# A change to a kernel

A Trainium2 kernel in Tile. Each change is traced through the code before it is run; then its result is given, and at the end why.

## The inputs

From the reference program:

~~~python
D_MODEL = 1024
BATCH = 1
SEQ = 512
DEPTH = 2
CHUNK = 64
EPS = 1e-6
HEAD_DIM = 64
H_A = D_MODEL // (2 * HEAD_DIM)
A_PREV_CHUNKS = 8
MAX_REL_DIST = 256
H_B = D_MODEL // (2 * HEAD_DIM)
H_B_KV = H_B // 4
B_WINDOW = 128
B_PREV_CHUNKS = B_WINDOW // CHUNK
ATTN_PROJ = 3 * H_A * HEAD_DIM + H_B * HEAD_DIM + 2 * H_B_KV * HEAD_DIM
D_INNER = 2 * D_MODEL
SSM_HEAD_DIM = 64
SSM_HEADS = D_INNER // SSM_HEAD_DIM
SSM_GROUPS = 4
SSM_STATE = 128
SSM_CONV = 4
SSD_CHUNK = 64
SSM_CONV_CH = D_INNER + 2 * SSM_GROUPS * SSM_STATE
SSM_PROJ = D_INNER + SSM_CONV_CH + SSM_HEADS
D_FF = ((8 * D_MODEL // 3 + 127) // 128) * 128
FFN_CONV = 3
kernel_name = "chunk_causal_hybrid_attn_ssd_convffn"
_drawn_inputs = setup_inputs
def setup_inputs(seed: int = 0) -> dict:
    key = jax.random.key(seed)
    ks = jax.random.split(key, 24)
    n_even, n_odd = (DEPTH + 1) // 2, DEPTH // 2
    nrm = lambda k, shape, scale: jax.random.normal(k, shape, jnp.float32) * scale
    dt0 = jnp.exp(jax.random.uniform(ks[15], (n_odd, SSM_HEADS), jnp.float32,
                                     np.log(1e-3), np.log(1e-1)))
    return {
        "x": nrm(ks[0], (BATCH, SEQ, D_MODEL), 1.0),
        "norm_mix": 1.0 + nrm(ks[1], (DEPTH, D_MODEL), 0.05),
        "norm_ffn": 1.0 + nrm(ks[2], (DEPTH, D_MODEL), 0.05),
        "attn_w_in": nrm(ks[3], (n_even, D_MODEL, ATTN_PROJ), D_MODEL ** -0.5),
        "attn_w_out": nrm(ks[4], (n_even, (H_A + H_B) * HEAD_DIM, D_MODEL), ((H_A + H_B) * HEAD_DIM) ** -0.5),
        "relpos_table": nrm(ks[5], (n_even, H_A, 2 * MAX_REL_DIST + 1), 0.2),
        "q_norm_a": 1.0 + nrm(ks[6], (n_even, HEAD_DIM), 0.05),
        "k_norm_a": 1.0 + nrm(ks[7], (n_even, HEAD_DIM), 0.05),
        "q_norm_b": 1.0 + nrm(ks[8], (n_even, HEAD_DIM), 0.05),
        "k_norm_b": 1.0 + nrm(ks[9], (n_even, HEAD_DIM), 0.05),
        "sinks": nrm(ks[10], (n_even, H_B), 0.5),
        "ssm_w_in": nrm(ks[11], (n_odd, D_MODEL, SSM_PROJ), D_MODEL ** -0.5),
        "ssm_conv_w": nrm(ks[12], (n_odd, SSM_CONV, SSM_CONV_CH), SSM_CONV ** -0.5),
        "ssm_conv_b": nrm(ks[13], (n_odd, SSM_CONV_CH), 0.02),
        "ssm_dt_bias": dt0 + jnp.log(-jnp.expm1(-dt0)),
        "ssm_a_log": jnp.log(jax.random.uniform(ks[14], (n_odd, SSM_HEADS), jnp.float32, 1.0, 16.0)),
        "ssm_d": 1.0 + nrm(ks[16], (n_odd, SSM_HEADS), 0.1),
        "ssm_norm": 1.0 + nrm(ks[17], (n_odd, D_INNER), 0.05),
        "ssm_w_out": nrm(ks[18], (n_odd, D_INNER, D_MODEL), D_INNER ** -0.5),
        "ffn_w_in": nrm(ks[19], (DEPTH, D_MODEL, 2 * D_FF), D_MODEL ** -0.5),
        "ffn_conv_w": nrm(ks[20], (DEPTH, FFN_CONV, D_FF), FFN_CONV ** -0.5),
        "ffn_conv_b": nrm(ks[21], (DEPTH, D_FF), 0.02),
        "ffn_w_out": nrm(ks[22], (DEPTH, D_FF, D_MODEL), D_FF ** -0.5),
    }
def setup_inputs(seed=0):
    import zlib
    import numpy as np
    out = dict(_drawn_inputs(seed))
    spreads = {}
    factors = {'q_norm_a': 8.0,
     'k_norm_a': 8.0,
     'q_norm_b': 5.695,
     'k_norm_b': 4.854,
     'sinks': 3.01,
     'ssm_conv_b': 2.855,
     'ffn_conv_b': 3.706,
     'relpos_table': 3.413}
    for name, (base, spread) in spreads.items():
        noise = np.random.default_rng([zlib.crc32(name.encode()), seed]).standard_normal(out[name].shape)
        drawn = base * np.exp(spread * noise) if base else spread * noise
        out[name] = __import__('jax').numpy.asarray(drawn.astype(out[name].dtype))
    for name, factor in factors.items():
        out[name] = (out[name] * factor).astype(out[name].dtype)
    return out
~~~

## The kernel

This version passes the check below. Parts that the changes do not touch are left out, as marked.

~~~python
from contextlib import ExitStack
from itertools import islice
import concourse.bass as bass
import concourse.tile as tile
from concourse import mybir
from concourse._compat import with_exitstack
F32 = mybir.dt.float32
F32R = mybir.dt.float32r
I32 = mybir.dt.int32
AF = mybir.ActivationFunctionType
ALU = mybir.AluOpType
AX = mybir.AxisListType
P = 128
S = 512
NT = S // P
KD = 8
NF = 22
FPARTS = ((0, 8), (8, 16), (16, 22))
EPS = 1e-6
NEG = -1e30
C_NM = (0, 8)
C_NF = (16, 24)
C_FW = (32, 32 + 88)
C_SW = 208
C_SNW = 328
C_SD = 344
C_QK = 360
C_DTB = 364
C_ALOG = 365
C_SINK = 366
NPAR = 374
BUFS = {"s": 54, "d": 6, "c": 14}
WBUFS = (3, 4, 4)
PSBUFS = (4, 3, 1)
LEAD = (10, 8, 8, 16, 30.0, 28.0)
EARLY = 5
GATES = 1
LATE = 1
BACK = 5
WARM = 14
@with_exitstack
def trunk(ctx: ExitStack, tc: tile.TileContext, xin, w_ai, w_av, w_ao_b, w_ao_a, relp, w_dt, w_si, w_so,
          w_fi, w_fo_a, w_fo_b, par, cst, out):
    nc = tc.nc
    con = ctx.enter_context(tc.tile_pool(name="con", bufs=1))
    sp = ctx.enter_context(tc.tile_pool(name="sp", bufs=1))
    wp = ctx.enter_context(tc.tile_pool(name="wp", bufs=4))
    sm = ctx.enter_context(tc.tile_pool(name="sm", bufs=12))
    dp = ctx.enter_context(tc.tile_pool(name="dp", bufs=1, space=bass.MemoryType.DRAM))
    ps = ctx.enter_context(tc.tile_pool(name="ps", bufs=1, space=bass.MemoryType.PSUM))
    ps2 = ctx.enter_context(tc.tile_pool(name="ps2", bufs=PSBUFS[2], space=bass.MemoryType.PSUM))
    uid = [0]
    def nm(s):
        uid[0] += 1
        return f"{s}{uid[0]}"
    def slot(dt=F32, tag="s"):
        return sp.tile([P, S], dt, tag=tag, bufs=BUFS[tag], name=nm(tag))
    def dslot():
        return slot(tag="d")
    def cslot():
        return slot(tag="c")
    def mmps():
        return ps.tile([P, S], F32, tag="mm", bufs=PSBUFS[0], name=nm("mm"))
    def axps():
        return ps.tile([P, S], F32, tag="ax", bufs=PSBUFS[1], name=nm("ax"))
    def pops():
        return ps2.tile([P, S], F32, tag="po", name=nm("po"))
    def small(n):
        return sm.tile([P, 32], F32, tag="sm", name=nm("sm"))[:, :n]
    X = [None] * KD
    pt = con.tile([P, NPAR], F32, name="pt")
    pg = con.tile([P, KD], F32, name="pg")
    x0 = slot(tag="c")
    nc.scalar.dma_start(pg, par[:, C_NM[0]:C_NM[0] + KD])
    for i in range(2):
        nc.scalar.dma_start(x0[:, i * 256:(i + 1) * 256], xin[0, :, i * 256:(i + 1) * 256])
    ident = con.tile([P, P], F32, name="ident")
    tri = con.tile([P, P], F32, name="tri")
    ones = con.tile([P, P], F32, name="ones")
    nc.vector.memset(ones, 1.0)
    def parameters():
        nc.sync.dma_start(ident, cst[:, 0:P])
        nc.sync.dma_start(pt[:, KD:], par[:, KD:])
        nc.gpsimd.tensor_scalar(pt[:, C_FW[0]:C_SNW], pt[:, C_FW[0]:C_SNW], 0.5, None, ALU.mult)
        nc.gpsimd.tensor_scalar(pt[:, C_QK:C_QK + 1], pt[:, C_QK:C_QK + 1], 0.125, None, ALU.mult)
        nc.gpsimd.tensor_scalar(pt[:, C_QK + 2:C_QK + 3], pt[:, C_QK + 2:C_QK + 3], 0.125, None, ALU.mult)
    def col(c):
        return pt[:, c:c + 1] if c >= KD else pg[:, c:c + 1]
    def warm(n):
        acc = axps()[:, :P]
        for i in range(n):
            nc.tensor.matmul(acc, ones, ones, start=i == 0, stop=i == n - 1)
    warm(WARM)
    def wload(src, n=1024, pieces=1):
        raw = wp.tile([P, 1024], F32, tag="wr", bufs=WBUFS[0], name=nm("wr"))
        h = wp.tile([P, 1024], F32R, tag="wh", bufs=WBUFS[1], name=nm("wh"))
        lo = wp.tile([P, 1024], F32R, tag="wl", bufs=WBUFS[2], name=nm("wl"))
        split = wsplit(src, raw, h, lo, n, pieces)
        if pieces > 1:
            return (h, lo), split
        next(split)
        return h, lo
    def wsplit(src, raw, h, lo, n, pieces):
        w = n // pieces
        for i in range(pieces):
            cs = slice(i * w, (i + 1) * w)
            nc.sync.dma_start(raw[:, cs], src[:, cs])
            nc.scalar.copy(h[:, cs], raw[:, cs])
            nc.vector.tensor_tensor(lo[:, cs], raw[:, cs], h[:, cs].bitcast(F32), ALU.subtract)
            yield
    def mm3(dst, quads, start=True, stop=True):
        seq = [(q[0], q[2]) for q in quads] + [(q[1], q[2]) for q in quads] + [(q[0], q[3]) for q in quads]
        n = len(seq)
        for i, (a, b) in enumerate(seq):
            nc.tensor.matmul(dst, a, b, start=start and i == 0, stop=stop and i == n - 1)
    def split_scaled(src, g, h, lo):
        nc.scalar.activation(h, src, AF.Copy, scale=g)
        remainder(src, g, h, lo)
    def remainder(src, g, h, lo):
        nc.vector.scalar_tensor_tensor(lo, src, g, h.bitcast(F32), ALU.mult, ALU.subtract)
    def rsqrt(v, n):
        y, t = small(n), small(n)
        yi = y.bitcast(I32)
        nc.vector.tensor_scalar(yi, v.bitcast(I32), 1, None, ALU.logical_shift_right)
        nc.vector.tensor_scalar(yi, yi, -1, 0x5F3759DF, ALU.mult, ALU.add)
        for i in range(3):
            nc.vector.tensor_tensor(t, y, y, ALU.mult)
            nc.vector.scalar_tensor_tensor(t, t, -0.5, v, ALU.mult, ALU.mult)
            nc.vector.scalar_tensor_tensor(y, t, 1.5, y, ALU.add, ALU.mult)
        return y
    class Sq:
        def __init__(self, n, pool):
            self.acc, self.i, self.n, self.pool = None, 0, n, pool
        def add(self, src):
            sq = dslot()
            nc.scalar.activation(sq, src, AF.Square)
            self.i += 1
            if self.acc is None:
                self.acc = sq
            else:
                eng = nc.gpsimd if self.pool == "adds" and self.i < self.n else nc.vector
                dst = dslot()
                eng.tensor_tensor(dst, self.acc, sq, ALU.add)
                self.acc = dst
        def rstd(self, n):
            tp = axps()
            for t in range(NT):
                nc.tensor.transpose(tp[:, t * P:(t + 1) * P], self.acc[:, t * P:(t + 1) * P], ident)
            ss = small(NT)
            nc.vector.tensor_reduce(ss, tp.rearrange("p (t c) -> p t c", t=NT), AX.X, ALU.add)
            v = small(NT)
            nc.vector.tensor_scalar(v, ss, 1.0 / n, EPS, ALU.mult, ALU.add)
            return rsqrt(v, NT)
        def rows(self, r):
            bp = axps()
            for t in range(NT):
                nc.tensor.transpose(bp[:, t * P:(t + 1) * P], r[:, t:t + 1].to_broadcast([P, P]), ident)
            R = slot()
            nc.scalar.copy(R, bp)
            return R
    class Operand:
        def __init__(self, g0, pool="adds"):
            self.g0, self.h, self.l, self.sq = g0, [None] * KD, [None] * KD, Sq(KD, pool)
            self.due, self.unsquared = [], []
        def take(self, k, late=0, back=0):
            g, h, lo = col(self.g0 + k), slot(F32R), slot(F32R)
            self.h[k], self.l[k] = h, lo
            nc.scalar.activation(h, X[k], AF.Copy, scale=g)
            self.unsquared.append(X[k])
            self.due.append((X[k], g, h, lo))
            while len(self.due) > (late if k < KD - 1 else 0):
                remainder(*self.due.pop(0))
            self.squares(back)
        def squares(self, back=0):
            while len(self.unsquared) > back:
                self.sq.add(self.unsquared.pop(0))
        def put(self, k, x):
            self.h[k], self.l[k] = slot(F32R), slot(F32R)
            n = 2 if k == 0 else 1
            for i in range(n):
                cs = slice(i * S // n, (i + 1) * S // n)
                split_scaled(x[:, cs], col(self.g0 + k), self.h[k][:, cs], self.l[k][:, cs])
            self.due.append(x)
            while len(self.due) > (1 if k < KD - 1 else 0):
                self.sq.add(self.due.pop(0))
    def accumulate(m, acc, nxt=None, late=0, back=0):
        nc.vector.tensor_tensor(X[m], X[m], acc, ALU.add)
        if nxt is not None:
            nxt.take(m, late, back)
    def weave(a, ta, b, tb, lead=0.0):
        pa, pb = 0.0, -lead
        da = db = False
        while not (da and db):
            if not da and (db or pa / ta <= pb / tb):
                c = next(a, None)
                da = c is None
                pa += c or 0.0
            else:
                c = next(b, None)
                db = c is None
                pb += c or 0.0
    def chain(*gens):
        for g in gens:
            yield from g
    def attention(op, nxt, first):
        r = con.tile([P, NT], F32, name="ra")
        r2 = con.tile([P, NT], F32, name="ra2")
        def token_scales():
            nc.vector.tensor_copy(r, op.sq.rstd(1024))
            nc.vector.scalar_tensor_tensor(r2, r, 1.0 / 64, r, ALU.mult, ALU.mult)
        nsink = con.tile([P, 8], F32, name="nsink")
        dist = con.tile([P, 256], F32, name="dist")
        def constants():
            parameters()
            nc.gpsimd.tensor_scalar(nsink, pt[:, C_SINK:C_SINK + 8], -1.0, None, ALU.mult)
            nc.sync.dma_start(dist, cst[:, 2 * P:2 * P + 256])
            nc.sync.dma_start(tri, cst[:, P:2 * P])
        def head_scales(ss, nh):
            n = NT * nh
            v = small(n)
            ex = lambda a: a.unsqueeze(2).to_broadcast([P, NT, nh])
            w3 = lambda a: a.rearrange("p (t h) -> p t h", t=NT)
            nc.vector.tensor_tensor(w3(v), w3(ss), ex(r2), ALU.mult)
            nc.vector.tensor_scalar(v, v, EPS, None, ALU.add)
            f = rsqrt(v, n)
            nc.vector.tensor_tensor(w3(f), w3(f), ex(r), ALU.mult)
            return f
        HALF = (slice(0, 64), slice(64, P))
        def queries(qn, c0, g):
            res = []
            for b in range(2):
                tp = axps()
                for t in range(NT):
                    nc.tensor.transpose(tp[:, t * P:(t + 1) * P], qn[t][:, c0 + b * P:c0 + (b + 1) * P], ident)
                for i in range(2):
                    q = slot(F32R)
                    own, other = HALF[i], HALF[1 - i]
                    nc.scalar.activation(q[own, :], tp[own, :], AF.Copy, scale=g[own, :])
                    nc.vector.scalar_tensor_tensor(q[other, :], tp[own, :], g[own, :], q[own, :].bitcast(F32),
                                                   ALU.mult, ALU.subtract)
                    res.append(q)
            return res
        def keys(kn, n, g):
            hi, lo = [], []
            for h in range(n):
                tp = axps()
                for t in range(NT):
                    nc.tensor.transpose(tp[:, t * P:(t + 1) * P], kn[t][:, h * P:(h + 1) * P], ident)
                kh, kl = slot(F32R), slot(F32R)
                nc.scalar.activation(kh, tp, AF.Copy, scale=g)
                nc.vector.scalar_tensor_tensor(kl, tp, g, kh.bitcast(F32), ALU.mult, ALU.subtract)
                hi.append(kh)
                lo.append(kl)
            return hi, lo
        def project(wsrc, width, evict, mid):
            us = [mmps()[:, :width] for _ in range(NT)]
            w = None
            per = 1024 // width
            for k in range(KD):
                if k % per == 0:
                    w = wsrc(k // per)
                wh, wl = (a[:, (k % per) * width:(k % per + 1) * width] for a in w(k % per))
                for t in range(NT):
                    ts = slice(t * P, (t + 1) * P)
                    seq = ((op.h[k][:, ts], wh), (op.l[k][:, ts], wh), (op.h[k][:, ts], wl))
                    for i, (a, b) in enumerate(seq):
                        nc.tensor.matmul(us[t], a, b, start=k == 0 and i == 0, stop=k == KD - 1 and i == 2)
                    if k == KD - 1:
                        evict(t, us[t])
                mid(k)
                yield 0.34 * width / 64
        def whole(grp):
            def get(i):
                w = wload(w_ai[grp, i] if grp < 4 else w_av[i])
                return lambda _: w
            return get
        def scores(q, kh, kl, p, k0, width, bias, init, st, n):
            sc = axps()[:, :width]
            ts, ks = slice(p * P, (p + 1) * P), slice(k0, k0 + width)
            nc.tensor.matmul(sc, q[:, ts], kh[:, ks], start=True, stop=False)
            nc.tensor.matmul(sc, q[:, ts], kl[:, ks], start=False, stop=True)
            e = cslot()[:, :width]
            nc.vector.tensor_tensor_reduce(e, sc, bias, -1.0, init, ALU.add, ALU.min, st[:, n:n + 1])
            nc.scalar.activation(e, e, AF.Exp, bias=st[:, n:n + 1], scale=-1.0, accum_out=st[:, 8 + n:9 + n])
            return e
        def flip(e, width):
            tp = axps()[:, :width]
            for b in range(width // P):
                nc.tensor.transpose(tp[:, b * P:(b + 1) * P], e[:, b * P:(b + 1) * P], ident)
            pT = cslot()[:, :width]
            nc.scalar.copy(pT, tp)
            return pT
        def totals(st, sink):
            if sink is not None:
                x = small(8)
                v = lambda a: a.rearrange("q (i p) -> q i p", i=2)
                nc.vector.tensor_tensor(v(x), v(st[:, 0:8]), sink.unsqueeze(2).to_broadcast([P, 2, NT]), ALU.add)
                nc.scalar.activation(x, x, AF.Exp)
                nc.vector.tensor_tensor(st[:, 8:16], st[:, 8:16], x, ALU.add)
# ... lines 300 to 302 left out
            for i in range(2):
                nc.scalar.copy(wide.rearrange("q (p i d) -> q p i d", p=NT, i=2)[:, :, i, :],
                               rec[:, i * NT:(i + 1) * NT].unsqueeze(2).to_broadcast([P, NT, 64]))
            bp = axps()
            for p in range(NT):
                nc.tensor.transpose(bp[:, p * P:(p + 1) * P], wide[:, p * P:(p + 1) * P], ident)
            R = dslot()
            nc.scalar.copy(R, bp)
            return R
        def finish_pair(po, R):
            t = dslot()
            nc.vector.tensor_tensor(t, po, R, ALU.mult)
            h = slot(F32R)
            lo = slot(F32R)
            nc.scalar.copy(h, t)
            nc.vector.tensor_tensor(lo, t, h.bitcast(F32), ALU.subtract)
            return h, lo
        def pv(po, units, p, kts, vap):
            n = len(kts)
            for j, kt in enumerate(kts):
                for i in range(2):
                    nc.tensor.matmul(po[i * 64:(i + 1) * 64, p * P:(p + 1) * P], vap(i, kt),
                                     units[i][:, j * P:(j + 1) * P], start=j == 0, stop=j == n - 1)
        def heads(outs, score_fn, span, vap, sink_fn):
# ... lines 327 to 329 left out
            for x in range(n + 2):
# ... lines 331 to 336 left out
                if 0 <= x - 1 < n:
                    j, p = units[x - 1]
                    fl[x - 1] = [flip(e, span(p)[1] * P) for e in es.pop(x - 1)]
                    if p == NT - 1:
                        R[j] = totals(st[j], sink_fn(j))
                    yield 1.0
                if x - 2 >= 0:
                    j, p = units[x - 2]
                    if p == 0:
                        po = pops()
                    k0, w = span(p)
                    pv(po, fl.pop(x - 2), p, range(k0, k0 + w), lambda i, kt: vap(j, i, kt))
                    if p == NT - 1:
                        outs.append(finish_pair(po, R[j]))
                    yield 1.0
        def heads_b(outs, q, k, vs, half):
            bias = {}
            def score(j, i, p, st):
                h = half * 4 + j * 2 + i
                if p == 0:
                    bias[i] = cslot()[:, :256]
                    nc.gpsimd.tensor_scalar(bias[i], dist, -(2.0 ** -(h + 1)), None, ALU.mult)
                k0, n = span(p)
                return scores(q[2 * j + i], k[0][half], k[1][half], p, k0 * P, n * P, bias[i][:, 256 - n * P:],
                              nsink[:, h:h + 1], st, i * NT + p)
            def span(p):
                return max(0, p - 1), min(2, p + 1)
            c0 = C_SINK + half * 4
            return heads(outs, score, span, lambda j, i, kt: vs[kt][:, half * 64:(half + 1) * 64],
                         lambda j: pt[:, c0 + 2 * j:c0 + 2 * j + 2])
        def heads_a(outs, q, k, vs, half):
            bias = {}
            def score(j, i, p, st):
                h = half * 4 + j * 2 + i
                if p == 0:
                    bias[i] = cslot()
                    nc.sync.dma_start(bias[i], relp[h])
                    nc.gpsimd.memset(bias[i][0:64, 448:512], NEG)
                n = (p + 1) * P
                return scores(q[2 * j + i], k[0][2 * j + i], k[1][2 * j + i], p, 0, n, bias[i][:, S - n:], 1e30,
                              st, i * NT + p)
            return heads(outs, score, lambda p: (0, p + 1),
                         lambda j, i, kt: vs[kt][:, (j * 2 + i) * 64:(j * 2 + i + 1) * 64], lambda j: None)
        def out_part(w_src, nk, per, o, last):
            for c in range(KD // per):
                wh, wl = wload(w_src[c])
                for mi in range(per):
                    m = c * per + mi
                    acc = mmps()
                    quads = []
                    for k in range(nk):
                        s0 = k * per * P + mi * P
                        quads.append((wh[:, s0:s0 + P], wl[:, s0:s0 + P], o[k][0], o[k][1]))
                    mm3(acc, quads)
                    accumulate(m, acc, nxt if last else None, LATE, BACK)
                    yield 0.65 * nk
        def v_tiles(vs, n):
            return [vs[t * n // S][:, t * n % S:t * n % S + n] for t in range(NT)]
        def parts(grps):
            late = [None]
            def turn_late():
                if late[0] is not None:
                    late[0]()
                    late[0] = None
            for grp, (nh, nv, turns) in enumerate(grps):
                width = nh * 64 + nv
                raw, vs = [None] * NT, []
                ss = small(nh * NT) if nh else None
                def v_copy(t, src):
                    per = S // nv
                    if t % per == 0:
                        vs.append(slot())
                    nc.scalar.activation(vs[-1][:, t % per * nv:(t % per + 1) * nv], src, AF.Copy, scale=r[:, t:t + 1])
                def evict(t, u):
                    if nh:
                        keep = width if grp == 0 else nh * 64
                        raw[t] = dslot()
                        nc.scalar.copy(raw[t][:, :keep], u[:, :keep])
                    if nv and grp:
                        v_copy(t, u[:, nh * 64:])
                def mid(k):
                    if k == 1 and nh:
                        turn_late()
                yield from project(first if grp == 0 else whole(grp), width, evict, mid)
                if not nh:
                    turn_late()
                if grp == 0:
                    token_scales()
                for t in range(NT if nh else 0):
                    sq = cslot()[:, :nh * 64]
                    nc.scalar.activation(sq, raw[t][:, :nh * 64], AF.Square)
                    nc.vector.tensor_reduce(ss[:, t * nh:(t + 1) * nh], sq.rearrange("p (h d) -> p h d", h=nh),
                                            AX.X, ALU.add)
                if nv and grp == 0:
                    for t in range(NT):
                        v_copy(t, raw[t][:, nh * 64:])
                twice = [None] * NT
                if nh:
                    f = head_scales(ss, nh)
                    nk = sum(n for _, name, _, n, _ in turns if name == "k")
                    nq = nh - nk
                    for t in range(NT):
                        w = raw[t][:, :nh * 64].rearrange("p (h d) -> p h d", h=nh)
                        ft = f[:, nh * t:nh * t + nh].unsqueeze(2)
                        if nk:
                            twice[t] = cslot()
                            nc.vector.tensor_tensor(
                                twice[t][:, :nk * P].rearrange("p (h e d) -> p h e d", h=nk, e=2),
                                w[:, nq:, :].unsqueeze(2).to_broadcast([P, nk, 2, 64]),
                                ft[:, nq:, :].unsqueeze(3).to_broadcast([P, nk, 2, 64]), ALU.mult)
                        if nq:
                            nc.vector.tensor_tensor(w[:, :nq, :], w[:, :nq, :], ft[:, :nq, :].to_broadcast([P, nq, 64]),
                                                    ALU.mult)
                def turn(raw=raw, twice=twice, vs=vs, nv=nv, turns=turns):
                    for res, name, c0, n, g in turns:
                        if name == "v":
                            res["v"] = v_tiles(vs, nv)
                        elif name == "q":
                            res["q"] = queries(raw, c0, g)
                        else:
                            res["k"] = keys(twice, n, g)
                if nh:
                    late[0] = turn
                else:
                    turn()
        def run(gen):
            for _ in gen:
                pass
        gq, gk = col(C_QK), col(C_QK + 1)
        gqb, gkb = col(C_QK + 2), col(C_QK + 3)
        oB, oA0, oA1 = [], [], []
        b0, b1, a0, a1 = {}, {}, {}, {}
        proj_all = parts([(6, 128, [(b0, "k", 256, 2, gkb), (b0, "v", 0, 0, None), (b0, "q", 0, 4, gqb)]),
                          (8, 0, [(b1, "q", 0, 4, gqb), (a0, "q", 256, 4, gq)]),
                          (4, 256, [(a0, "k", 0, 4, gk), (a0, "v", 0, 0, None)]),
                          (8, 0, [(a1, "q", 0, 4, gq), (a1, "k", 256, 4, gk)]),
                          (0, 256, [(a1, "v", 0, 0, None)])])
        def residual():
            for k in range(KD):
                X[k] = slot()
                nc.sync.dma_start(X[k], xin[k])
            yield 0.0
        dense = chain(proj_all, residual(), out_part(w_ao_b, 4, 2, oB, False), out_part(w_ao_a[0], 2, 4, oA0, False))
        run(islice(dense, 8))
        constants()
        run(islice(dense, LEAD[0] - 8))
        weave(heads_b(oB, b0["q"], b0["k"], b0["v"], 0), 24, islice(dense, LEAD[1]), LEAD[1] * 2.7)
        weave(heads_b(oB, b1["q"], b0["k"], b0["v"], 1), 24, islice(dense, LEAD[2]), LEAD[2] * 2.7)
        weave(heads_a(oA0, a0["q"], a0["k"], a0["v"], 0), 24, islice(dense, LEAD[3]), LEAD[4])
        weave(heads_a(oA1, a1["q"], a1["k"], a1["v"], 1), 24, dense, LEAD[5])
        run(out_part(w_ao_a[1], 2, 4, oA1, True))
    def ffn(layer, op, nxt):
        R = None
        cw = C_FW[layer]
        G = [None] * NF
        def dense(src):
            wh, wl = wload(src)
            acc = mmps()
            mm3(acc, [(wh[:, k * P:(k + 1) * P], wl[:, k * P:(k + 1) * P], op.h[k], op.l[k]) for k in range(KD)])
            return acc
        def in_tile(f):
            nonlocal R
            gate = dense(w_fi[layer, f, 0])
            if f == 0:
                op.squares()
                r = op.sq.rstd(1024)
            up = dense(w_fi[layer, f, 1])
            if f == 0:
                R = op.sq.rows(r)
            g = dslot()
            nc.vector.tensor_tensor(g, gate, R, ALU.mult)
            c = dslot()
            nc.scalar.activation(c, g, AF.Identity, bias=col(cw + 4 * f + 3), scale=col(cw + 4 * f + 2))
            for j, sh in ((1, 1), (0, 2)):
                nc.vector.scalar_tensor_tensor(c[:, sh:], g[:, :S - sh], col(cw + 4 * f + j), c[:, sh:],
                                               ALU.mult, ALU.add)
            th = dslot()
            nc.scalar.activation(th, c, AF.Tanh)
            nc.vector.scalar_tensor_tensor(c, th, 1.0, c, ALU.add, ALU.mult)
            u = dslot()
            nc.vector.tensor_tensor(u, up, R, ALU.mult)
            nc.vector.tensor_tensor(u, u, c, ALU.mult)
            h = slot(F32R)
            lo = slot(F32R)
            nc.scalar.copy(h, u)
            nc.vector.tensor_tensor(lo, u, h.bitcast(F32), ALU.subtract)
            G[f] = (h, lo)
        def out_tile(p, m):
            f0, f1 = FPARTS[p]
            n = (f1 - f0) * P
            wh, wl = wload(w_fo_a[layer, p, m] if p < 2 else w_fo_b[layer, m], n)
            last = p == 2 and nxt is None
            halves = 2 if last and m == KD - 1 else 1
            for i in range(halves):
                cs = slice(i * S // halves, (i + 1) * S // halves)
# ... lines 532 to 534 left out
                if last:
                    nc.vector.tensor_tensor(X[m][:, cs], X[m][:, cs], acc, ALU.add)
                    nc.sync.dma_start(out[m, :, cs], X[m][:, cs])
                else:
                    accumulate(m, acc, nxt if p == 2 else None)
        for f in range(0, 9):
            in_tile(f)
# ... lines 542 to 553 left out
    def ssd(op, nxt, wdt):
        r = op.sq.rstd(1024)
        xh, xl = [], []
        def normalise(k0, k1):
            for k in range(k0, k1):
                xn = dslot()
                nc.vector.scalar_tensor_tensor(xn, X[k], col(op.g0 + k), R, ALU.mult, ALU.mult)
                h = slot(F32R)
                lo = slot(F32R)
                nc.scalar.copy(h, xn)
                nc.vector.tensor_tensor(lo, xn, h.bitcast(F32), ALU.subtract)
                xh.append(h)
                xl.append(lo)
        def dense(i, h, lo):
            wh, wl = wload(w_si[i])
            acc = mmps()
            mm3(acc, [(wh[:, k * P:(k + 1) * P], wl[:, k * P:(k + 1) * P], h[k], lo[k]) for k in range(KD)])
            return acc
        def cst128(name):
            return con.tile([P, P], F32, name=name)
# ... lines 574 to 589 left out
        a_neg = con.tile([P, 1], F32, name="a_neg")
        nc.scalar.activation(a_neg, col(C_ALOG), AF.Exp)
        nc.vector.tensor_scalar(a_neg, a_neg, -1.0, None, ALU.mult)
        raw = mmps()[:, :P]
# ... lines 594 to 599 left out
        R = op.sq.rows(r)
        v = con.tile([P, P], F32, name="v")
# ... lines 602 to 605 left out
        scr = dp.tile([P, P], F32, name="scr")
        ta = con.tile([P, S], F32, name="ta")
        e, s2, q, da = (ta[:, i * P:(i + 1) * P] for i in range(4))
        def softplus():
            nc.vector.tensor_scalar(v, v, col(C_DTB), None, ALU.add)
            nc.scalar.activation(e, v, AF.Abs)
            nc.scalar.activation(e, e, AF.Exp, scale=-1.0)
            nc.vector.tensor_scalar(q, e, 2.0, None, ALU.add)
            nc.vector.reciprocal(q, q)
# ... lines 615 to 623 left out
        def dt_turn():
            tp = axps()
            nc.tensor.transpose(tp[:, 0:P], v, ident)
            nc.tensor.transpose(tp[:, P:2 * P], da, ident)
            nc.scalar.copy(dtok, tp[:, 0:P])
            nc.scalar.copy(s2, tp[:, P:2 * P])
        def dt_sums():
            cp = axps()
            nc.tensor.matmul(cp[:, 0:P], tri, s2, start=True, stop=True)
            nc.tensor.matmul(cp[:, P:2 * P], s2, tri, start=True, stop=True)
            nc.tensor.matmul(cp[:, 2 * P:3 * P], ones, s2, start=True, stop=True)
            nc.scalar.copy(q, cp[:, P:2 * P])
            nc.sync.dma_start(scr, q)
            nc.scalar.copy(acs, cp[:, 0:P])
            nc.scalar.activation(elast, cp[:, 2 * P:3 * P], AF.Exp)
            nc.vector.tensor_tensor(ew, cp[:, 2 * P:3 * P], acs, ALU.subtract)
            nc.scalar.activation(ew, ew, AF.Exp)
        def gate(i):
            u = dense(i, xh, xl)
            z = slot()
            nc.scalar.activation(z, u, AF.Tanh, scale=0.5)
            nc.vector.scalar_tensor_tensor(z, z, 1.0, u, ALU.add, ALU.mult)
            return z
        v8 = lambda a, n: a.rearrange("p (h c) -> p h c", h=n)
        def scan_fns(g, bT, cT, xs):
            def ahead(c):
                cs = slice(c * P, (c + 1) * P)
                hc = c * 32 + g * 8
                bc = []
                for hf in range(2):
                    b = cslot()
                    src = scr[hc + 4 * hf:hc + 4 * hf + 4, :]
                    nc.sync.dma_start(b, bass.AP(tensor=src.tensor, offset=src.offset, ap=[[0, P], [1, S]]))
                    bc.append(b)
                m = axps()
                nc.tensor.matmul(m[:, 0:P], bT[:, cs], cT[:, cs], start=True, stop=True)
                nc.tensor.transpose(m[:, P:2 * P], bT[:, cs], ident)
                cb = cslot()
                nc.vector.tensor_tensor(cb[:, 0:P], m[:, 0:P], tri, ALU.mult)
                nc.scalar.copy(cb[:, P:2 * P], m[:, P:2 * P])
                xt = axps()
                for j in range(4):
                    nc.tensor.transpose(xt[:, j * P:(j + 1) * P], xs[j][:, cs], ident)
                xdt = cslot()
                nc.vector.tensor_tensor(v8(xdt, 8), v8(xt, 8),
                                        dtok[:, hc:hc + 8].unsqueeze(2).to_broadcast([P, 8, 64]), ALU.mult)
                mt, ce = [], []
                for hf in range(2):
                    hs = hc + 4 * hf
                    t = cslot()
                    for i in range(4):
                        nc.scalar.activation(t[:, i * P:(i + 1) * P], bc[hf][:, i * P:(i + 1) * P], AF.Relu,
                                             bias=acs[:, hs + i:hs + i + 1], scale=-1.0)
                    nc.scalar.activation(t, t, AF.Exp, scale=-1.0)
                    nc.vector.tensor_tensor(v8(t, 4), v8(t, 4),
                                            cb[:, 0:P].unsqueeze(1).to_broadcast([P, 4, P]), ALU.mult)
                    mt.append(t)
                    if c > 0:
                        nc.scalar.activation(bc[hf], bc[hf], AF.Exp)
                        nc.vector.tensor_tensor(v8(bc[hf], 4), v8(bc[hf], 4),
                                                cT[:, cs].unsqueeze(1).to_broadcast([P, 4, P]), ALU.mult)
                        ce.append(bc[hf])
                return cb, xdt, mt, ce
            def step(c, state, cb, xdt, mt, ce):
                cs = slice(c * P, (c + 1) * P)
                hc = c * 32 + g * 8
                new = None
                if c < NT - 1:
                    xw = cslot()
                    nc.vector.tensor_tensor(v8(xw, 8), v8(xdt, 8),
                                            ew[:, hc:hc + 8].unsqueeze(2).to_broadcast([P, 8, 64]), ALU.mult)
                    sps = axps()
                    nc.tensor.matmul(sps, cb[:, P:2 * P], xw, start=True, stop=True)
                    new = cslot()
                    if state is None:
                        nc.scalar.copy(new, sps)
                    else:
                        nc.vector.tensor_tensor(v8(new, 8), v8(state, 8),
                                                elast[:, hc:hc + 8].unsqueeze(2).to_broadcast([P, 8, 64]), ALU.mult)
                        nc.vector.tensor_tensor(new, new, sps, ALU.add)
                yp = pops()
                for j in range(4):
                    for i in range(2):
                        h = 2 * j + i
                        nc.tensor.matmul(yp[i * 64:(i + 1) * 64, j * P:(j + 1) * P], xdt[:, h * 64:(h + 1) * 64],
                                         mt[h // 4][:, (h % 4) * P:(h % 4 + 1) * P], start=True, stop=c == 0)
                    if c > 0:
                        for i in range(2):
                            h = 2 * j + i
                            nc.tensor.matmul(yp[i * 64:(i + 1) * 64, j * P:(j + 1) * P],
                                             state[:, h * 64:(h + 1) * 64],
                                             ce[h // 4][:, (h % 4) * P:(h % 4 + 1) * P], start=False, stop=True)
# ... lines 716 to 719 left out
            return ahead, step
        def scan(ahead, step, prev):
            state = None
            for c in range(1, NT + 1):
                cur = None
                if c < NT:
                    cur = ahead(c)
                    yield 1.0
                state = step(c - 1, state, *prev)
                yield 1.0
                prev = cur
        def gated(g, ys, zs, res, rows):
            sq = Sq(4, None)
            for j in range(4):
# ... lines 734 to 743 left out
        def out_part(g, y, rows, last):
            for c in range(4):
                wh, wl = wload(w_so[g, c])
                for mi in range(2):
                    m = 2 * c + mi
                    acc = mmps()
                    mm3(acc, [(wh[:, k * 256 + mi * P:k * 256 + mi * P + P],
                               wl[:, k * 256 + mi * P:k * 256 + mi * P + P], *y[k]) for k in range(4)])
                    t = dslot()
                    nc.vector.tensor_tensor(t, acc, rows[0], ALU.mult)
                    accumulate(m, t, nxt if last else None, LATE, BACK)
                    yield 2.6
        def convs(g, res):
            i0 = 10 * g
            for n, ti in enumerate([16 + g, 20 + g] + [4 * g + j for j in range(4)]):
                res.append(conv(i0 + n, ti))
                yield 5.2
        def first_convs(res):
            after = (lambda: normalise(0, 4), lambda: normalise(4, KD), softplus, dt_turn, dt_sums, lambda: None)
            for n, ti in enumerate((16, 20, 0, 1, 2, 3)):
                res.append(conv(n, ti, n < EARLY, head if n == 0 else None))
                after[n]()
        def gates(g, res):
            for j in range(4):
                res.append(gate(10 * g + 6 + j))
                yield 5.2
        def begin(g, cvs, res):
            ahead, step = scan_fns(g, cvs[0], cvs[1], cvs[2:])
            res.extend([ahead, step, ahead(0)])
            yield 1.0
        cv = [[] for _ in range(4)]
        first_convs(cv[0])
        sc = []
        for _ in begin(0, cv[0], sc):
# ... lines 778 to 781 left out
        for g in range(4):
            nsc = []
            fill, cost = [zg[g]], 5.2 * (4 - GATES if g else 4)
            if g < 3:
                fill += [convs(g + 1, cv[g + 1]), begin(g + 1, cv[g + 1], nsc)]
# ... lines 787 to 793 left out
            yn, rows = [], []
            ahead_fill = islice(zg[g + 1], GATES) if g < 3 else rest
            weave(ahead_fill, 5.2 * GATES if g < 3 else 20.8, gated(g, cv[g][2:], zs[g], yn, rows), 3)
            sc = nsc
        for _ in out_part(3, yn, rows, True):
            pass
    def dt_weights():
        w = con.tile([P, KD * 32], F32, name="wdt")
        nc.sync.dma_start(w, w_dt)
        w3 = w.rearrange("p (k h) -> p k h", k=KD)
        g = pt[:, C_NM[1]:C_NM[1] + KD].unsqueeze(2).to_broadcast([P, KD, 32])
        nc.vector.tensor_tensor(w3, w3, g, ALU.mult)
        return w
    op = Operand(C_NM[0], pool=None)
    state = {}
    def first(i):
        def get(j):
            k = 2 * i + j
            if j == 0:
                state["w"], state["split"] = wload(w_ai[0, i], pieces=2)
            x = x0 if k == 0 else cslot()
            if k > 0:
                nc.sync.dma_start(x, xin[k])
            next(state["split"])
            op.put(k, x)
            return state["w"]
        return get
    n1 = Operand(C_NF[0], pool=None)
    attention(op, n1, first)
    n2 = Operand(C_NM[1])
    wdt = dt_weights()
    ffn(0, n1, n2)
    n3 = Operand(C_NF[1], pool=None)
    ssd(n2, n3, wdt)
    ffn(1, n3, None)
def _layout(inp):
    import numpy as np
    a = {k: np.asarray(v) for k, v in inp.items()}
    c = np.ascontiguousarray
    d = {}
    d["xin"] = c(a["x"][0].T).reshape(8, 128, 512)
    w = a["attn_w_in"][0]
    cols = [np.r_[1536:1792, 2048:2304], np.r_[1792:2048, 0:256], np.r_[512:768, 1024:1280],
# ... lines 837 to 858 left out
    w = a["ffn_w_in"].reshape(2, 8, 128, 2, 22, 128)
    d["w_fi"] = c(w.transpose(0, 4, 3, 2, 1, 5).reshape(2, 22, 2, 128, 1024))
    w = a["ffn_w_out"]
    d["w_fo_a"] = c(w[:, :2048].reshape(2, 2, 8, 128, 8, 128).transpose(0, 1, 4, 3, 2, 5).reshape(2, 2, 8, 128, 1024))
# ... lines 863 to 867 left out
        par.append(np.stack(taps, axis=2).reshape(128, 88))
    taps = [cols(a["ssm_conv_w"][0, j]) for j in range(4)] + [cols(a["ssm_conv_b"][0])]
    par.append(np.stack(taps, axis=2).reshape(128, 120))
    par.append(cols(a["ssm_norm"][0]))
    par.append(cols(np.repeat(a["ssm_d"][0], 64)))
    for n in ("q_norm_a", "k_norm_a", "q_norm_b", "k_norm_b"):
        par.append(np.tile(a[n][0], 2)[:, None])
    par.append(np.tile(a["ssm_dt_bias"][0], 4)[:, None])
    par.append(np.tile(a["ssm_a_log"][0], 4)[:, None])
    par.append(np.tile(a["sinks"][0][None, :], (128, 1)))
# ... lines 878 to 886 left out
_ORDER = ["xin", "w_ai", "w_av", "w_ao_b", "w_ao_a", "relp", "w_dt", "w_si", "w_so", "w_fi", "w_fo_a", "w_fo_b", "par", "cst"]
def kernel(**inputs):
# ... lines 889 to 894 left out
    for name in _ORDER:
        arr = laid[name]
        arrays[f"in_{name}"] = arr
        args.append(nc.dram_tensor(f"in_{name}", arr.shape, mybir.dt.from_np(arr.dtype), kind="ExternalInput").ap())
    args.append(nc.dram_tensor("out_xt", (8, 128, 512), F32, kind="ExternalOutput").ap())
    with tile.TileContext(nc) as tc:
        trunk(tc, *args)
    res = run_bass_kernel_spmd(nc, [arrays], core_ids=[0])
# ... lines 903 to 905 left out
~~~

## The check

Each version is built for the chip and then run in the instruction-level simulator with its race detector on. The run must end, and the outputs must be finite and agree with the reference within bounds. A version can fail by a data race, a semaphore race, a deadlock, NaN or inf, wrong values, a read of memory that it has not written, or a refusal by the build. The simulator fills memory that was never written with NaN and refuses most reads of bytes that still belong to an earlier tile. Tile gives a tile its slot at its first write; tiles of one tag take their slots in the order in which the code first writes them, while other ready work may be reordered; a deadlock over slots is found when the kernel is built. The race detector takes semaphore waits and drains, with what follows from them, as order. Queue order serves between TensorE's matmuls and transposes, except in the row-tile case below; on another engine it does not order a compute instruction's write after an earlier compute instruction's read, whatever the distance. It also counts as data races, when nothing orders them, two engines on one PSUM bank and 32-partition quadrant, reads included; two matmuls from different row tiles of one tiling mode into one bank and quadrant; and two Pool instructions in which different Q7 cores both read or both write the same 16 partitions, the cores being counted from each operand's start partition. A wait on an engine's compute instruction covers its earlier compute instructions. Most reads of SBUF or PSUM bytes last written under another tensor's name are refused, padding included.

## Change 1, to the kernel above

~~~diff
--- before.py
+++ after.py
@@ -29,7 +29,7 @@
 C_ALOG = 365
 C_SINK = 366
 NPAR = 374
-BUFS = {"s": 54, "d": 6, "c": 14}
+BUFS = {"s": 54, "d": 6, "c": 12, "b": 4}
 WBUFS = (3, 4, 4)
 PSBUFS = (4, 3, 1)
 LEAD = (10, 8, 8, 16, 30.0, 28.0)
@@ -37,7 +37,7 @@
 GATES = 1
 LATE = 1
 BACK = 5
-WARM = 14
+WARM = 11
 @with_exitstack
 def trunk(ctx: ExitStack, tc: tile.TileContext, xin, w_ai, w_av, w_ao_b, w_ao_a, relp, w_dt, w_si, w_so,
           w_fi, w_fo_a, w_fo_b, par, cst, out):
@@ -72,8 +72,7 @@
     pg = con.tile([P, KD], F32, name="pg")
     x0 = slot(tag="c")
     nc.scalar.dma_start(pg, par[:, C_NM[0]:C_NM[0] + KD])
-    for i in range(2):
-        nc.scalar.dma_start(x0[:, i * 256:(i + 1) * 256], xin[0, :, i * 256:(i + 1) * 256])
+    nc.scalar.dma_start(x0[:, 0:256], xin[0, :, 0:256])
     ident = con.tile([P, P], F32, name="ident")
     tri = con.tile([P, P], F32, name="tri")
     ones = con.tile([P, P], F32, name="ones")
@@ -240,17 +239,21 @@
                                                    ALU.mult, ALU.subtract)
                     res.append(q)
             return res
-        def keys(kn, n, g):
+        def keys(kn, c0, n, g):
             hi, lo = [], []
-            for h in range(n):
+            for b in range(n // 2):
                 tp = axps()
                 for t in range(NT):
-                    nc.tensor.transpose(tp[:, t * P:(t + 1) * P], kn[t][:, h * P:(h + 1) * P], ident)
-                kh, kl = slot(F32R), slot(F32R)
-                nc.scalar.activation(kh, tp, AF.Copy, scale=g)
-                nc.vector.scalar_tensor_tensor(kl, tp, g, kh.bitcast(F32), ALU.mult, ALU.subtract)
-                hi.append(kh)
-                lo.append(kl)
+                    nc.tensor.transpose(tp[:, t * P:(t + 1) * P], kn[t][:, c0 + b * P:c0 + (b + 1) * P], ident)
+                for own in HALF:
+                    kh, kl = slot(F32R), slot(F32R)
+                    for dst in HALF:
+                        nc.scalar.activation(kh[dst, :], tp[own, :], AF.Copy, scale=g[own, :])
+                    for dst in HALF:
+                        nc.vector.scalar_tensor_tensor(kl[dst, :], tp[own, :], g[own, :], kh[own, :].bitcast(F32),
+                                                       ALU.mult, ALU.subtract)
+                    hi.append(kh)
+                    lo.append(kl)
             return hi, lo
         def project(wsrc, width, evict, mid):
             us = [mmps()[:, :width] for _ in range(NT)]
@@ -354,7 +357,7 @@
             def score(j, i, p, st):
                 h = half * 4 + j * 2 + i
                 if p == 0:
-                    bias[i] = cslot()[:, :256]
+                    bias[i] = slot(tag="b")[:, :256]
                     nc.gpsimd.tensor_scalar(bias[i], dist, -(2.0 ** -(h + 1)), None, ALU.mult)
                 k0, n = span(p)
                 return scores(q[2 * j + i], k[0][half], k[1][half], p, k0 * P, n * P, bias[i][:, 256 - n * P:],
@@ -369,7 +372,7 @@
             def score(j, i, p, st):
                 h = half * 4 + j * 2 + i
                 if p == 0:
-                    bias[i] = cslot()
+                    bias[i] = slot(tag="b")
                     nc.sync.dma_start(bias[i], relp[h])
                     nc.gpsimd.memset(bias[i][0:64, 448:512], NEG)
                 n = (p + 1) * P
@@ -430,31 +433,20 @@
                 if nv and grp == 0:
                     for t in range(NT):
                         v_copy(t, raw[t][:, nh * 64:])
-                twice = [None] * NT
                 if nh:
                     f = head_scales(ss, nh)
-                    nk = sum(n for _, name, _, n, _ in turns if name == "k")
-                    nq = nh - nk
                     for t in range(NT):
                         w = raw[t][:, :nh * 64].rearrange("p (h d) -> p h d", h=nh)
-                        ft = f[:, nh * t:nh * t + nh].unsqueeze(2)
-                        if nk:
-                            twice[t] = cslot()
-                            nc.vector.tensor_tensor(
-                                twice[t][:, :nk * P].rearrange("p (h e d) -> p h e d", h=nk, e=2),
-                                w[:, nq:, :].unsqueeze(2).to_broadcast([P, nk, 2, 64]),
-                                ft[:, nq:, :].unsqueeze(3).to_broadcast([P, nk, 2, 64]), ALU.mult)
-                        if nq:
-                            nc.vector.tensor_tensor(w[:, :nq, :], w[:, :nq, :], ft[:, :nq, :].to_broadcast([P, nq, 64]),
-                                                    ALU.mult)
-                def turn(raw=raw, twice=twice, vs=vs, nv=nv, turns=turns):
+                        nc.vector.tensor_tensor(w, w, f[:, nh * t:nh * t + nh].unsqueeze(2).to_broadcast([P, nh, 64]),
+                                                ALU.mult)
+                def turn(raw=raw, vs=vs, nv=nv, turns=turns):
                     for res, name, c0, n, g in turns:
                         if name == "v":
                             res["v"] = v_tiles(vs, nv)
                         elif name == "q":
                             res["q"] = queries(raw, c0, g)
                         else:
-                            res["k"] = keys(twice, n, g)
+                            res["k"] = keys(raw, c0, n, g)
                 if nh:
                     late[0] = turn
                 else:
@@ -489,6 +481,7 @@
         R = None
         cw = C_FW[layer]
         G = [None] * NF
+        ahead = []
         def dense(src):
             wh, wl = wload(src)
             acc = mmps()
@@ -496,12 +489,13 @@
             return acc
         def in_tile(f):
             nonlocal R
-            gate = dense(w_fi[layer, f, 0])
+            gate = ahead.pop() if ahead else dense(w_fi[layer, f, 0])
             if f == 0:
                 op.squares()
-                r = op.sq.rstd(1024)
             up = dense(w_fi[layer, f, 1])
             if f == 0:
+                r = op.sq.rstd(1024)
+                ahead.append(dense(w_fi[layer, 1, 0]))
                 R = op.sq.rows(r)
             g = dslot()
             nc.vector.tensor_tensor(g, gate, R, ALU.mult)
@@ -658,7 +652,7 @@
                 m = axps()
                 nc.tensor.matmul(m[:, 0:P], bT[:, cs], cT[:, cs], start=True, stop=True)
                 nc.tensor.transpose(m[:, P:2 * P], bT[:, cs], ident)
-                cb = cslot()
+                cb = slot(tag="b")
                 nc.vector.tensor_tensor(cb[:, 0:P], m[:, 0:P], tri, ALU.mult)
                 nc.scalar.copy(cb[:, P:2 * P], m[:, P:2 * P])
                 xt = axps()
@@ -812,9 +806,12 @@
             if j == 0:
                 state["w"], state["split"] = wload(w_ai[0, i], pieces=2)
             x = x0 if k == 0 else cslot()
-            if k > 0:
+            if k == 0:
+                next(state["split"])
+                nc.sync.dma_start(x[:, 256:S], xin[k, :, 256:S])
+            else:
                 nc.sync.dma_start(x, xin[k])
-            next(state["split"])
+                next(state["split"])
             op.put(k, x)
             return state["w"]
         return get
~~~

### Trace

1. The diff, in order.
   - `BUFS`: tag "c" goes from 14 to 12, and a new tag "b" has 4 slots of [128,512] fp32.
   - `WARM` goes from 14 to 11 matmuls into one "ax" bank.
   - `x0`: only columns 0:256 are loaded at the start, on the scalar queue.
   - `keys`: takes `c0`, transposes pairs of heads from `raw`, and writes each half of `kh`/`kl` from `tp[own, :]`.
   - `heads_b`, `heads_a`: bias tiles move from "c" to "b".
   - `parts`: `twice` is removed; all heads of `raw` are scaled in place, and `turn` passes `raw, c0` to `keys`.
   - `ffn`: the list `ahead` holds the gate of f=1, computed before `rows`; `rstd` comes after `up`.
   - `ahead(c)` in the scan: `cb` moves to "b".
   - `first`: for k=0, one weight piece, then the DMA of columns 256:512 of `x0`.

2. Space. Streaming slots: 54+6+12+4 = 76 of 2048 B, 155,648 B; this was 74, so growth is 4096 B. The `wp` pool has 3+4+4 = 11 tiles of 4096 B, 45,056 B. `sm` is 12 x 128 = 1536 B. Printed `con` tiles:
   - pt 1496, pg 32, ident/tri/ones 1536;
   - ra, ra2 and nsink 64, dist 1024;
   - a_neg 4, v 512, ta 2048, wdt 1024;
   - `dtok`, `acs`, `elast`, `ew`, taken as four 512 B tiles from `cst128`, 2048.

   That makes 9788 B. The sum is 212,028 B; rounding four small tiles to 32 B gives about 212,096. The Trainium skill's SBUF page gives 224 KiB less 16 KiB of descriptor scratch, about 208 KiB. About 700 B remain. Lines 574 to 589 are left out, so one or two further 512 B tiles cannot be excluded. On printed names it fits; this stays a small risk.

3. `x0`. Is every byte written before it is read? At k=0, `wload(..., pieces=2)` returns a generator; `next(state["split"])` issues weight piece 0, then `nc.sync.dma_start(x[:, 256:S], xin[k, :, 256:S])` fills the rest. `op.put(0, x)` follows, reading 0:256 and then 256:512, and the square is delayed to k=1. Both DMAs are traced before their readers, and Tile gives the waits. The second piece is taken at k=1 in the `else`. At k=2, j is 0 and a new generator starts. Each generator is advanced twice; closed.

4. Columns in `keys`. Group 0 has nh=6, with k at `c0=256`, n=2: columns 256:384, heads 4 and 5, b=0 only. Group 2: `c0=0`, n=4, columns 0:128 and 128:256. Group 3: `c0=256`, columns 256:384 and 384:512. After transposition, rows 0:64 are head 2b and rows 64:128 head 2b+1, and the `own` loop appends them in that order. The old version put the same head into both halves through `twice`. Now `kh[dst, :]` for both `dst` holds the rounded `tp[own]*g[own]`. `g` is `np.tile(a[n][0], 2)`, so its halves agree. `kl[dst]` subtracts `kh[own]`, which equals `kh[dst]`. Scores keep q_hi and q_lo against duplicated keys.

5. Are the operands legal? The VectorE instruction reads `tp[own]` (its one PSUM tensor), `kh[own]` and scalar `g[own]`, all starting at the same partition 0 or 64; only the output moves by 64. That is the shape of `queries`' `q[other, :]` write. The SBUF inputs start in one quadrant, which meets the VectorE page's warning about inputs in different quadrants. The ScalarE copy has input and scale at `own` and output at `dst`: 64 partitions, starts 0 and 64. The Trainium skill states no restriction on ScalarE's output start against its input; each operand carries its own start address. A little uncertainty stays, since no printed ScalarE instruction shifted partitions before.

6. Order in `keys`. The second half's ScalarE reads of `tp[64:]` and the VectorE reads of `tp[0:64]` are in different quadrants. For the same half, VectorE needs `kh[own]` from ScalarE. With own=0 the ScalarE write of `kh[64:]` also reads `tp[0:64]`, and the `kl` reads could coincide with that; Tile's bank tracker serialises two engines on one bank. All reads of `tp` precede its reuse through the tile release. Closed.

7. In-place scaling. `w` covers `raw[t][:, :nh*64]`. In group 0, `v_copy` reads columns 384:512, disjoint. `f` is [128, NT*nh], and slice nh*t..nh*t+nh is broadcast to 64. The squares were taken earlier, and the write follows that read through Tile's dependency. Values agree with the removed two-branch code.

8. Does holding `raw` longer jam tag "d" (6)? Group 2's four tiles now live until `mid(1)` of group 3, before group 3's evictions at k=7. In between, `heads` needs `R` and the `t` of `finish_pair`: 4+2 = 6. Group 1 already held four tiles in the same way during the first `heads_b`. Group 3's tiles wait until after group 4, which evicts only v. Where the left-out `totals` lines put `wide` is not visible, but group 1 or 3 would have met the same need. Closed.

9. Tags "c" and "b". Biases: two per j, two j alive at most, 4 slots; the fifth waits for reads traced earlier. In the attention "c" loses biases and `twice`, so 12 is looser than before. In the scan, at step(1): previous xdt, two mt, two ce = 5; current 5; state 1; xw makes 12. `new` waits for xw, whose last reader is the `sps` matmul, which does not need `new`. The old count was the same with two `cb` in 14. `cb` alive: previous, current, possibly the next group's: 3 of 4. No cycle. `cb` writes and reads only 0:256, so no stale read.

10. `ffn`. At f=0: gate, up, then the ahead gate: three "mm" banks of 4. `rstd` and `rows` use "ax". Traced next, g and u release two. At f=1 `ahead.pop()` returns the product of `w_fi[layer, 1, 0]`, the same tile; then `up` takes another bank. For f≥2 the list is empty. `op.sq.acc` lives through `up`, with no "d" tile allocated between. `r` in "sm" faces no new allocation. Closed.

11. The warm-up only reduces matmuls on a bank that nobody reads; the start and stop flags follow `n`.

12. Weighing. No certain fault is found. The riskiest new access is the ScalarE write to `kh[dst, :]` from `tp[own, :]`, closed by `scale=g[own, :]` matching the input and by `kl` reading `kh[own, :]`. The slim SBUF margin is the other residue. The forecast is that the version should pass.

Verdict before the run: it passes the check (chance of passing: 83 in 100).

### Result

The version passed the check. It also gave the right result on a Trainium2 chip.

## Why change 1 passed

A near version deadlocked:

~~~text
DeadlockException: Deadlock detected!
Tile c1399_6784 (needed by I-6785, InstActivation from kernel.py::669) is waiting for a slot of tag 'c' of pool 'sp' (bufs=12); all of that tag's slots are held by c1346_6481, c1348_6489, c1365_6591, c1379_6693, c1380_6695, c1384_6708, c1385_6710, c1386_6719, c1393_6767, c1394_6769, c1396_6774, c1398_6782.
Tile mm1505_7332 (needed by I-7333, InstMatmult from kernel.py::114) is waiting for a slot of tag 'mm' of pool 'ps' (bufs=4); all of that tag's slots are held by mm1472_7137, mm1477_7171, mm1486_7224, mm1491_7258.
[cut]
~~~

From that version to this one:

~~~diff
--- before.py
+++ after.py
@@ -653,5 +653,5 @@
                 nc.tensor.matmul(m[:, 0:P], bT[:, cs], cT[:, cs], start=True, stop=True)
                 nc.tensor.transpose(m[:, P:2 * P], bT[:, cs], ident)
-                cb = cslot()
+                cb = slot(tag="b")
                 nc.vector.tensor_tensor(cb[:, 0:P], m[:, 0:P], tri, ALU.mult)
                 nc.scalar.copy(cb[:, P:2 * P], m[:, P:2 * P])
~~~

The tightest place is tag "c", now 12 slots, where the scan meets the next group's `begin`. What keeps it right is `cb = slot(tag="b")`. The near version had `cslot()` there and deadlocked with all 12 held.

Counting the allocations in `ahead` in the order of the printed names, the holders are likely these:
- c1346 and c1348, `cb` and `xdt` of chunk 2, with c1365 the state (3);
- c1379, c1380, c1384, c1385 and c1386, chunk 3's two `bc`, `xdt` and two `t` (5);
- c1393, c1394, c1396 and c1398, the next group's two `bc`, `cb` and `xdt` (4).

c1399 is then that group's first `t`, written by the Relu. The first three need step(2)'s `xw` and `new`, which come later in code order; chunk 3 needs the state that step makes; the next group needs its `t`. The rule, stated under the check, is that tiles of one tag are first written in code order, so `xw` cannot pass `t`.

With c1346 and c1396 in "b", 10 are held. Both `t` fit, making 12. At c = 0 the two `bc` end after their Relu reads, which leaves room for `xw` and `new`. Tag "b" needs at most three `cb` of 4.

The trace in hindsight. Step 9 was the deciding one, but its "c" count was incomplete. Its 5 + 5 + 1 + 1 = 12 covers two chunks of one group; the next group's `begin`, which it counted only for "b", was not added for "c". That case likely holds 12 in the near version before the first `t`, and 10 here. Step 12 therefore named a lesser risk, the partition shift in `kh[dst, :]`.

The result settles step 2's space margin, which rested on the left-out lines, and step 5's doubt: the simulator and the chip run both accepted the shifted ScalarE output. Step 8's reliance on the unseen `totals` lines also held. The weave lines around `fill` are left out, so the trace order of `begin` before step(2) is inferred from the names.

To carry over. When a tag loses slots in a woven scan, count its live tiles also where the next group's first chunk is begun before the current group's last steps, and check that the next tile in code order can get a slot without any later tile of that tag.
